# A change to a kernel

A Trainium2 kernel in raw Bass. Each change is traced through the code before it is run; then its result is given, and at the end why.

## The inputs

From the reference program:

~~~python
D_MODEL = 1024
BATCH = 1
SEQ = 1024
DEPTH = 1
EPS = 1e-6
NEG_INF = -1e30
A_HEADS = 8
A_HEAD_DIM = 64
A_WIDTH = A_HEADS * A_HEAD_DIM
DILATED_PATTERNS = ((128, 1), (512, 4), (2048, 16))
A_BLOCK = 64
REL_BUCKETS = 32
REL_MAX_DISTANCE = 1024
B_HEADS = 8
B_Q_LORA = 256
B_KV_LORA = 128
B_QK_NOPE = 64
B_QK_ROPE = 32
B_V_DIM = 64
B_WIDTH = B_HEADS * B_V_DIM
ROPE_THETA = 10000.0
B_Q_BLOCK = 128
MIX_WIDTH = A_WIDTH + B_WIDTH
IN_PROJ_WIDTH = 3 * A_WIDTH + B_Q_LORA + B_KV_LORA + B_QK_ROPE
N_GROUPS = 4
EXPERTS_PER_GROUP = 8
N_EXPERTS = N_GROUPS * EXPERTS_PER_GROUP
TOP_K_IN_GROUP = 2
EXPERT_FF = 256
MOE_BLOCK = 128
DEPTH_2 = 2
N_EVEN = (DEPTH_2 + 1) // 2
N_ODD = DEPTH_2 // 2
RET_HEADS = 4
RET_DK = 64
RET_DV = 128
RET_CHUNK = 128
ROPE_BASE = 10000.0
SB_HEADS = 8
SB_DH = 64
SB_BLOCK = 128
HG_HEADS = 4
HG_DK = 128
HG_DV = 128
HG_CHUNK = 16
LRU_WIDTH = 512
LRU_BLOCKS = 8
LRU_BW = LRU_WIDTH // LRU_BLOCKS
CONV_W = 4
LRU_C = 8.0
RET_QK = RET_HEADS * RET_DK
def setup_inputs(seed=0):
    out = dict(first_inputs(seed))
    for name, value in second_inputs(seed + 1).items():
        if name != "x":
            out[name + "_2"] = value
    return out
def setup_inputs(seed=0):
    import zlib
    import numpy as np
    out = dict(_drawn_inputs(seed))
    spreads = {}
    factors = {'b_router_group': 4.819,
     'b_router_expert': 5.334,
     'conv_b_2': 3.436,
     'lru_b_a_2': 61.721,
     'lru_b_x_2': 33.888,
     'post_norm_w_2': 2.67}
    for name, (base, spread) in spreads.items():
        noise = np.random.default_rng([zlib.crc32(name.encode()), seed]).standard_normal(out[name].shape)
        drawn = base * np.exp(spread * noise) if base else spread * noise
        out[name] = __import__('jax').numpy.asarray(drawn.astype(out[name].dtype))
    for name, factor in factors.items():
        out[name] = (out[name] * factor).astype(out[name].dtype)
    return out
~~~

## The kernel

This version passes the check below. Parts that the changes do not touch are left out, as marked.

~~~python
import math
from contextlib import ExitStack, contextmanager
import numpy as np
import concourse.bass as bass
from concourse import mybir
F32 = mybir.dt.float32
F32R = mybir.dt.float32r
U32 = mybir.dt.uint32
ALU = mybir.AluOpType
ACT = mybir.ActivationFunctionType
AX = mybir.AxisListType
P = 128
D = 1024
S = 1024
NT = S // P
# ... lines 16 to 25 left out
    def sem(self, name):
        s = self.nc.alloc_semaphore(name)
        self.sems.append(s)
        return s
@contextmanager
def stage(nc):
    st = Stage(nc)
# ... lines 33 to 42 left out
def product(pe, out, n, a, b, before=None):
# ... lines 44 to 49 left out
def project(nc, name, hT, nk, chunks, gain=None, also=None, ring=NT, nraw=2, beside=None, front=None):
# ... lines 51 to 74 left out
    with stage(nc) as st:
# ... lines 76 to 109 left out
        with nc.Block() as block:
# ... lines 111 to 148 left out
            def _(pe):
                for g, ch in enumerate(chunks):
# ... lines 151 to 155 left out
                    for j in range(groups(ch)):
# ... lines 157 to 169 left out
                        else:
                            c0 = (j // 2) * P
# ... lines 172 to 336 left out
    def __init__(self, nc, st, name, ident, width, loads, groups, hT=None, y_psum=None, post=None,
                 gate=None, expert_rows=None, keep=None, keep_normed=None, z_gain=None, ns=2,
                 junk_in_z=False):
# ... lines 340 to 361 left out
        self.tp = [st.ps(f"{name}_tp{u}", [P, width]) for u in range(self.nt)] if hT is not None else None
        sem = lambda n: st.sem(name + n)
# ... lines 364 to 370 left out
        self.turned, self.hi_ok, self.lo_ok = sem("_turned"), sem("_hi_ok"), sem("_lo_ok")
# ... lines 372 to 403 left out
        for c0, w, src in self.loads:
            sp.dma_start(self.x[:, u, c0:c0 + w], src(t)).then_inc(self.tile_in[u], 16)
        for c0, w, src in self.gate or []:
# ... lines 407 to 460 left out
        for n, (c0, w) in enumerate(self.groups):
# ... lines 462 to 572 left out
    for f, lag, eng in calls:
# ... lines 574 to 717 left out
        self.consts_in, self.mm, self.added, self.scaled, self.stored = (
            st.sem("bt_" + n) for n in ("in", "mm", "added", "scaled", "stored"))
# ... lines 720 to 771 left out
class Latent:
# ... lines 773 to 775 left out
        self.A, self.C, self.scr, self.ident, self.w = A, C, scr, ident, w
# ... lines 777 to 795 left out
        self.x_in = [st.sem(f"la_x_in{u}") for u in range(2)]
# ... lines 797 to 824 left out
    def load_first(self, sp):
        A = self.A
# ... lines 827 to 1049 left out
def dilated_attention(nc, ident, hT, bias, qk, v_src, near, apart, stat, beside):
# ... lines 1051 to 1055 left out
    with stage(nc) as st:
# ... lines 1057 to 1063 left out
        be = st.sb("aa_be", [P, 2, HN, QW])
# ... lines 1065 to 1077 left out
        pads_in, v0_in, v_in, stat_in, s_done, max_done, nm_done, p_done, turned, pT_ok, pv_done, o_done, edges, keys_ok = (
# ... lines 1079 to 1250 left out
class Merge:
# ... lines 1252 to 1254 left out
        self.st = st.sb("mg_st", [P, NT, 2, 2, 8])
# ... lines 1256 to 1258 left out
        self.st_in, self.a_in, self.d_ok, self.w_ok, self.step, self.c_ok, self.tile, self.stored = (
            st.sem("mg_" + n) for n in ("st_in", "a_in", "d_ok", "w_ok", "step", "c_ok", "tile", "stored"))
# ... lines 1261 to 1286 left out
    def rows(self, pool):
# ... lines 1288 to 1290 left out
        for t in range(NT):
# ... lines 1292 to 1295 left out
            pool.tensor_tensor(self.a[:, t, :], self.a[:, t, :], self.b[:, t, :], ALU.add).then_inc(self.tile, 1)
# ... lines 1297 to 1300 left out
def softmax_attention(nc, name, ident, heads, scale, q_src, k_src, v_src, out, rope, lead, merge=None):
# ... lines 1302 to 1306 left out
    with stage(nc) as st:
# ... lines 1308 to 1327 left out
        with nc.Block() as block:
# ... lines 1329 to 1370 left out
            def _(pool):
                def split_lo(u, done, hi):
                    def lo(dst, raw, n, total):
                        pool.tensor_tensor(dst, raw, dst.bitcast(F32), ALU.subtract).then_inc(lo_ok, n)
# ... lines 1375 to 1378 left out
                    pool.tensor_tensor(kl[:, u, :], kraw[:, u, :], kh[:, u, :].bitcast(F32),
                                       ALU.subtract).then_inc(lo_ok, 2)
# ... lines 1381 to 1462 left out
            def _(act):
                def split_hi(u, n):
                    dst, raw = ((qs, qraw), (kh, kraw), (rqs, rqraw))[n]
                    act.activation(dst[:, u, :], raw[:, u, :], ACT.Copy).then_inc(hi_ok, 1)
                if mg:
                    mg.scalar(act)
                def body(l, T):
                    if active(T, 2, total):
# ... lines 1471 to 1473 left out
                        act.activation(pT[:, m % 2, H:S], tps[:, H:S], ACT.Copy).then_inc(pT_b, 1)
# ... lines 1475 to 1553 left out
    c["before"] = np.concatenate([np.triu(np.ones((P, P)), 1), np.tile(pos, (P, 1)), row_of,
                                  np.tile(S * np.arange(1.0, 17), (P, 1))], 1).astype(np.float32)
# ... lines 1556 to 1579 left out
def route(nc, ident, hT, A, C, gates, idx, over, weights):
    with stage(nc) as st:
# ... lines 1582 to 1614 left out
        with nc.Block() as block:
            @block.sync
            def _(sp):
# ... lines 1618 to 1621 left out
                sp.dma_start(cst[:, :], C["router"].partition_broadcast(P)).then_inc(ins, 16)
                sp.dma_start(ltm[:, :], C["before"]).then_inc(ins, 16)
# ... lines 1624 to 1651 left out
            def _(act):
                for n in range(2):
                    act.wait_ge(lgT, n + 1)
                    act.activation(lt[:, n * BANK:(n + 1) * BANK], pt[0:NG + NE, n * BANK:(n + 1) * BANK], ACT.Copy).then_inc(lt_ok, 1)
# ... lines 1656 to 1660 left out
            def _(dve):
# ... lines 1662 to 1669 left out
                dve.tensor_tensor(ws[:, LO, :, :], wr[:, :, :], ws[:, HI, :, :].bitcast(F32), ALU.subtract).then_inc(split_ok, 1)
# ... lines 1671 to 1676 left out
                dve.tensor_tensor(g4[2][:, :, :], Lg, gm, ALU.subtract).then_inc(e_ready, 1)
# ... lines 1678 to 1688 left out
                def pick(src, mx, pm, eq, pri, hot):
# ... lines 1690 to 1693 left out
                    step(dve.tensor_tensor(hot, pri[:, :, :], pm[:, :].unsqueeze(2).to_broadcast(E8), ALU.is_equal))
                oh1, oh2 = oh[:, 0, :, :], oh[:, 1, :, :]
                pick(e32[1], c1[2], c1[3], e32[2], e32[3], oh1)
                step(dve.scalar_tensor_tensor(out=e32[5][:, :, :], in0=oh1, scalar=-4e30, in1=e32[1][:, :, :],
                                              op0=ALU.mult, op1=ALU.add))
                pick(e32[5], c1[4], c1[5], e32[6], e32[7], oh2)
                dve.tensor_tensor(c1[6][:, :], c1[4][:, :], c1[2][:, :], ALU.subtract).then_inc(e2_ready, 1)
                step(dve.tensor_tensor(M[:, :, :], oh1, oh2, ALU.add))
                step(dve.memset(cum[:, 0, :], 0.0))
                for t in range(NT):
                    ins_ = dve.tensor_tensor(cum[:, t + 1, :], cum[:, t, :], M[:, t, :], ALU.add)
# ... lines 1705 to 1712 left out
                step(dve.tensor_scalar(c1[9][:, :], c1[7][:, :], 1.0, None, ALU.add))
# ... lines 1714 to 1719 left out
                for j in range(1, 8):
                    step(dve.scalar_tensor_tensor(out=cnt[:, 1 + j, :], in0=cnt[:, 0, :], scalar=float(P * j), in1=cnt[:, j, :],
                                                  op0=ALU.is_gt, op1=ALU.add))
                nov, oend, obase = cnt[:, 8, :], cnt[:, 9, :], cnt[:, 10, :]
                step(dve.tensor_tensor_scan(oend, ones[:, 0:NE], nov, 0.0, ALU.mult, ALU.add))
                step(dve.tensor_tensor(obase, oend, nov, ALU.subtract))
                C8 = [P, 2, NT]
                place, low, tail, over_, key, inside, outside, row_in, row_out = (c[:, :, :] for c in c2)
                step(dve.scalar_tensor_tensor(out=e32[9][:, :, :], in0=obase.unsqueeze(1).to_broadcast(E8), scalar=float(S),
                                              in1=pr[:, 0:NT * NE].rearrange("p (t e) -> p t e", t=NT), op0=ALU.mult, op1=ALU.add))
                step(dve.tensor_tensor(sel[:, :, :, :], oh[:, :, :, :], e32[9][:, :, :].unsqueeze(1).to_broadcast([P, 2, NT, NE]),
# ... lines 1731 to 1735 left out
                for c in range(2):
                    dve.tensor_tensor(at[:, c, :, :], ltm[:, P:2 * P].unsqueeze(1).to_broadcast([P, NT, P]),
                                      low[:, c, :].unsqueeze(2).to_broadcast([P, NT, P]), ALU.is_equal).then_inc(at_ok, 1)
                step(dve.tensor_tensor(tail, place, low, ALU.subtract))
                step(dve.tensor_scalar(pu[:, 2, :, :], pu[:, 0, :, :], S - P, None, ALU.bitwise_and))
                step(dve.tensor_copy(over_, pu[:, 2, :, :]))
                step(dve.scalar_tensor_tensor(out=key, in0=over_, scalar=7.0, in1=tail, op0=ALU.mult, op1=ALU.add))
# ... lines 1743 to 1745 left out
                step(dve.tensor_tensor(row_out, row_of, row_in, ALU.subtract))
                step(dve.tensor_tensor(eq[:, :, :, :], ltm[:, 2 * P + 16:].unsqueeze(1).unsqueeze(1).to_broadcast([P, 2, NT, NB - NE]),
                                       key.unsqueeze(3).to_broadcast([P, 2, NT, NB - NE]), ALU.is_equal))
                dve.tensor_tensor(col[:, :, :, 0:NE], oh[:, :, :, :], row_in.unsqueeze(3).to_broadcast([P, 2, NT, NE]),
                                  ALU.mult).then_inc(col_ok, 1)
                dve.tensor_tensor(col[:, :, :, NE:], eq[:, :, :, :], row_out.unsqueeze(3).to_broadcast([P, 2, NT, NB - NE]),
                                  ALU.mult).then_inc(col_ok, 1)
                step(dve.tensor_tensor(ovb[:, :, :], oend.unsqueeze(1).to_broadcast([P, NOV, NE]),
                                       cst[:, 2 * NE:].unsqueeze(2).to_broadcast([P, NOV, NE]), ALU.is_le))
# ... lines 1755 to 1759 left out
                step(dve.tensor_scalar(dst[:, :], pd[:, 0:NB], float(FAR), None, ALU.add))
                step(dve.tensor_scalar(up[:, :], dst[:, :], float(S), float(S), ALU.is_ge, ALU.mult))
                step(dve.tensor_tensor(idx[:, 0, :], dst[:, :], up[:, :], ALU.subtract))
# ... lines 1763 to 1767 left out
NW, ND, NX = 3, 4, 3
# ... lines 1769 to 1784 left out
def experts(nc, ident, xn, A, hT, idx, y, over, weights):
# ... lines 1786 to 1790 left out
    with stage(nc) as st:
# ... lines 1792 to 1798 left out
        tp = st.ps("ex_tp", [P, D])
# ... lines 1800 to 1802 left out
        x_in = [st.sem(f"ex_x_in{s}") for s in range(NX)]
        w_hi, w_lo, turned, x_hi, x_lo, gu_ok, sig_ok, hh_ok, h2_ok, hturned, hT_ok, dn_ok, ob_a, ob_b = (
            st.sem("ex_" + n) for n in ("w_hi", "w_lo", "turned", "x_hi", "x_lo", "gu_ok", "sig_ok", "hh_ok", "h2_ok",
                                        "hturned", "hT_ok", "dn_ok", "ob_a", "ob_b"))
        stored = [st.sem(f"ex_stored{s}") for s in range(2)]
        f_idx, f_w, f_x, f_turned, f_xT, f_gu, f_sig, f_hh, f_h2, f_hturned, f_hT, f_dn, f_ob, f_stored, free, passed = (
            st.sem("fx_" + n) for n in ("idx", "w_in", "x_in", "turned", "xT_ok", "gu_ok", "sig_ok", "hh_ok", "h2_ok", "hturned",
                                        "hT_ok", "dn_ok", "ob_ok", "stored", "free", "passed"))
        f_gug, f_hTs = gu[0], hTs[:, 0, :, :]
        f_xTs = ob[:, 1, :].rearrange("p (k n) -> p k n", k=8)
        def further(eng, body):
            n = eng.value_load(over[0:1, NOV:NOV + 1], min_val=0, max_val=NOV)
            with eng.Fori(1, NOV) as j:
                with eng.If(n > j):
                    body(j)
        with nc.Block() as block:
# ... lines 1819 to 1838 left out
            def _(pool):
                for s in range(BLOCKS + 4):
                    if s < BLOCKS:
                        if s >= NX:
                            pool.wait_ge(turned, s - NX + 1)
                        pool.indirect_dma_start(xg[:, s % NX, :], None, xn, bass.IndirectOffsetOnAxis(ap=idx[:, 0, s:s + 1], axis=0),
                                                bounds_check=S - 1, oob_is_err=False).then_inc(x_in[s % NX], 16)
# ... lines 1846 to 1870 left out
            def _(pe):
                for s in range(BLOCKS + 2):
# ... lines 1873 to 1880 left out
                    if s < BLOCKS:
                        pe.wait_ge(x_in[s % NX], 16 * (s // NX + 1))
                        if s >= 1:
                            pe.wait_ge(x_lo, s)
                        for k in range(8):
                            mm = pe.transpose(tp[:, k * P:(k + 1) * P], xg[:, s % NX, k * P:(k + 1) * P], ident[:, :])
                        mm.then_inc(turned, 1)
# ... lines 1888 to 1907 left out
                def body(j):
                    pe.wait_ge(f_x, j * 16)
                    for k in range(8):
                        mm = pe.transpose(tp[:, k * P:(k + 1) * P], xg[:, 0, k * P:(k + 1) * P], ident[:, :])
# ... lines 1912 to 1931 left out
            def _(act):
                for s in range(BLOCKS + 2):
                    b = s - 2
                    if b >= 0:
# ... lines 1936 to 1938 left out
                        act.activation(hTs[:, b % 2, :, :].rearrange("p k n -> p (k n)"), tph[:, 0:2 * P], ACT.Copy).then_inc(hT_ok, 1)
                    if s < BLOCKS:
# ... lines 1941 to 1943 left out
                        for g in range(2):
                            act.activation(split(s, HI)[:, :, g, :], raw[:, s % NW, g, :].rearrange("p (k n) -> p k n", k=8),
                                           ACT.Copy).then_inc(w_hi, 1)
                            if g == 0:
                                act.wait_ge(turned, s + 1)
                                act.activation(xT[:, s % 2, HI, :, :].rearrange("p k n -> p (k n)"), tp[:, :], ACT.Copy).then_inc(x_hi, 1)
# ... lines 1950 to 1954 left out
                    if b >= 0:
# ... lines 1956 to 1958 left out
                        act.activation(ob[:, b % 2, 0:BANK], dn[:, 0:BANK], ACT.Copy).then_inc(ob_a, 1)
                def body(j):
# ... lines 1961 to 1963 left out
                    act.activation(f_hTs.rearrange("p k n -> p (k n)"), tph[:, 0:2 * P], ACT.Copy).then_inc(f_hT, 1)
                further(act, body)
            @block.vector
            def _(dve):
                for s in range(BLOCKS + 2):
                    if s < BLOCKS:
                        for g in range(2):
                            dve.wait_ge(w_hi, 2 * s + g + 1)
                            dve.tensor_tensor(split(s, LO)[:, :, g, :], raw[:, s % NW, g, :].rearrange("p (k n) -> p k n", k=8),
                                              split(s, HI)[:, :, g, :].bitcast(F32), ALU.subtract).then_inc(w_lo, 1)
                            if g == 0:
                                dve.wait_ge(x_hi, s + 1)
                                dve.tensor_tensor(xT[:, s % 2, LO, :, :].rearrange("p k n -> p (k n)"), tp[:, :],
                                                  xT[:, s % 2, HI, :, :].rearrange("p k n -> p (k n)").bitcast(F32),
                                                  ALU.subtract).then_inc(x_lo, 1)
# ... lines 1979 to 1993 left out
                def body(j):
                    dve.wait_ge(f_turned, j)
                    dve.tensor_copy(f_xTs.rearrange("p k n -> p (k n)"), tp[:, :]).then_inc(f_xT, 1)
# ... lines 1997 to 2004 left out
def moe(nc, A, C, scr, ident, hT):
    with ExitStack() as ctx:
        gates = ctx.enter_context(nc.sbuf_tensor("gates", [P, NT, 2], F32))
        idx = ctx.enter_context(nc.sbuf_tensor("row_of_slot", [P, 2, NB], U32))
        over = ctx.enter_context(nc.sbuf_tensor("over", [P, NOV + 1], U32))
        with stage(nc) as st:
            weights = ExpertWeights(st, A)
            route(nc, ident, hT, A, C, gates, idx, over, weights)
            experts(nc, ident, scr["xn"], A, hT, idx, scr["y"], over, weights)
        even_projection(nc, A, scr, hT, lambda st, spare: (
            Rows(nc, st, "e0", ident, D, [(0, D, lambda t: rows(scr["x1"], t))], [(0, D)], hT=hT,
                 expert_rows=(scr["y"], gates), post=A["g_final"], keep=scr["x2"]), None))
SCRATCH.update(x1=(S, D), xn=(S, D), y=(2 * S, D), x2=(S, D))
RH, RDV = 4, 128
def retention(nc, ident, rows_in, C, out):
    QK = 2 * RH
    def by_parity(ap, q):
        return ap.rearrange("p (j q n) -> p j q n", q=2, n=P)[:, :, q, :]
    with stage(nc) as st:
        x = st.sb("re_x", [P, 4, 1024])
        cs = st.sb("re_cs", [P, NT, 64])
        t1, t2, t3, t4 = (st.sb(f"re_t{i}", [P, 2, QK, 32]) for i in range(4))
        rot = st.sb("re_rot", [P, 4, QK, 64])
        dec = st.sb("re_dec", [P, 4, QK, 64])
        rowdec = st.sb("re_rowdec", [P, QK])
        dmat = st.sb("re_dmat", [P, RH * P])
        gch = st.sb("re_gch", [P, 2])
        qkT = st.sb("re_qkT", [P, 2, 6, P])
        sc = st.sb("re_sc", [P, 2, RH * P])
        state = st.sb("re_state", [P, 2, 2, RDV])
        ob = st.sb("re_ob", [P, 2, RH * RDV])
        tp = [st.ps(f"re_tp{i}", [P, BANK]) for i in range(2)]
# ... lines 2037 to 2078 stand in the diff
                    if s < NT:
                        u = s % 2
                        pe.wait_ge(rotated, 2 * (s + 1))
                        if s >= 1:
                            pe.wait_ge(T_ok, 2 * s)
                        r = rot[:, s % 4, :, :].rearrange("p h d -> p (h d)")
                        d = dec[:, s % 4, :, :].rearrange("p h d -> p (h d)")
                        for j in range(4):
                            pe.transpose(tp[0][:, j * P:(j + 1) * P], r[:, j * P:(j + 1) * P], ident[:, :])
                        pe.wait_ge(decayed, s + 1)
                        for j in range(2):
                            mm = pe.transpose(tp[1][:, j * P:(j + 1) * P], d[:, j * P:(j + 1) * P], ident[:, :])
                        mm.then_inc(turned, 1)
                    if s >= 1:
                        t = s - 1
                        u = t % 2
                        v = x[:, t % 4, 512:1024].rearrange("p (h n) -> p h n", n=RDV)
                        if t >= 1:
                            pe.wait_ge(state_ok, 2 * t + 1)
                        for h in range(RH):
                            p0, j = 64 * (h % 2), h // 2
                            mm = pe.matmul(kv[p0:p0 + 64, j * RDV:(j + 1) * RDV], dec[:, t % 4, RH + h, :], v[:, h, :],
                                           start=True, stop=True, skip_group_check=True)
                        mm.then_inc(kv_ok, 1)
                        pe.wait_ge(sc_ok, 2 * (t + 1))
                        pe.wait_ge(state_ok, 2 * t + 1)
                        if t >= 1:
                            pe.wait_ge(ob_ok, 2 * t)
                        for h in range(RH):
                            p0, j = 64 * (h % 2), h // 2
                            o = ops[h % 2][:, j * RDV:(j + 1) * RDV]
                            pe.matmul(o, sc[:, u, h * P:(h + 1) * P], v[:, h, :], start=True, stop=False)
                            mm = pe.matmul(o, qkT[p0:p0 + 64, u, 4 + j, :], state[p0:p0 + 64, u, j, :], start=False, stop=True)
                        mm.then_inc(o_ok, 1)
                    if s < NT:
                        u = s % 2
                        pe.wait_ge(T_ok, 2 * (s + 1))
                        if s >= 1:
                            pe.wait_ge(sc_ok, 2 * s)
                        for h in range(RH):
                            p0, j = 64 * (h % 2), h // 2
                            mm = pe.matmul(sps[h % 2][:, j * P:(j + 1) * P], qkT[p0:p0 + 64, u, 2 + j, :], qkT[p0:p0 + 64, u, j, :],
                                           start=True, stop=True)
                        mm.then_inc(s_ok, 1)
            @block.vector
            def _(dve):
                def decay(t):
                    dve.wait_ge(rotated, 2 * (t + 1))
                    if t >= 4:
                        dve.wait_ge(turned, t - 3)
# ... lines 2129 to 2147 stand in the diff
                        dve.wait_ge(kv_ok, t + 1)
                        dve.wait_ge(state_ok, 2 * t + 1)
                        if t >= 1:
                            dve.wait_ge(o_ok, t)
                        for j in range(2):
                            dve.scalar_tensor_tensor(out=state[:, 1 - u, j, :], in0=state[:, u, j, :], scalar=gch[:, j:j + 1],
                                                     in1=kv[:, j * RDV:(j + 1) * RDV], op0=ALU.mult, op1=ALU.add).then_inc(state_ok, 1)
                    if s < NT:
                        u = s % 2
                        dve.wait_ge(s_ok, s + 1)
                        for q in range(2):
                            dve.tensor_tensor(by_parity(sc[:, u, :], q), sps[q][:, 0:2 * P].rearrange("p (j n) -> p j n", j=2),
# ... lines 2160 to 2167 stand in the diff
                    for q in range(2):
                        act.activation(by_parity(ob[:, u, :], q), ops[q][:, 0:2 * P].rearrange("p (j n) -> p j n", j=2),
                                       ACT.Copy).then_inc(ob_ok, 1)
                    act.wait_ge(ob_ok, 2 * (t + 1))
                    act.dma_start(rows(out, t), ob[:, u, :]).then_inc(stored[u], 16)
                act.wait_ge(stored[0], 64)
                act.wait_ge(stored[1], 64)
def stick_breaking(nc, ident, heads, qkT_in, v_in_d, C, out):
    T8, DV = NT, 64
    total = heads * T8
    widths = [(i + 1) * P for i in range(T8)]
    with stage(nc) as st:
        qraw, kraw = (st.sb("sb_" + n, [P, 2, S]) for n in ("qraw", "kraw"))
        qs, kh, kl = (st.sb("sb_" + n, [P, 2, S], F32R) for n in ("qs", "kh", "kl"))
        v = st.sb("sb_v", [P, 2, NT, DV])
        be = st.sb("sb_be", [P, 4, S])
        pr = st.sb("sb_pr", [P, 2, S + 1])
        w = st.sb("sb_w", [P, 4, S])
        wT = st.sb("sb_wT", [P, 2, S])
        ones = st.sb("sb_ones", [P, S])
        masks = st.sb("sb_masks", [P, 2, P])
        far = st.sb("sb_far", [P, P], F32R)
        eye = st.sb("sb_eye", [P, P], F32R)
        o = st.sb("sb_ob", [P, 2, NT, DV])
        sps = [st.ps(f"sb_s{s}", [P, S]) for s in range(2)]
        tps = st.ps("sb_t", [P, S])
        ops = [st.ps(f"sb_op{s}", [P, BANK]) for s in range(2)]
        raw_in = [st.sem(f"sb_raw_in{s}") for s in range(2)]
        v_in = [st.sem(f"sb_v_in{s}") for s in range(2)]
        stored = [st.sem(f"sb_stored{s}") for s in range(2)]
        (consts_in, ones_ok, far_ok, hi_ok, lo_ok, z_ok, om_ok, be_ok, pr_ok, w_ok, turned_a, turned_b,
         wT_a, wT_b, pv_done, o_done) = (
            st.sem("sb_" + n) for n in ("consts", "ones_ok", "far_ok", "hi_ok", "lo_ok", "z_ok", "om_ok", "be_ok",
# ... lines 2201 to 2204 left out
        with nc.Block() as block:
            @block.sync
            def _(sp):
# ... lines 2208 to 2221 left out
                sp.dma_start(masks[:, :, :], C["strict"]).then_inc(consts_in, 16)
# ... lines 2223 to 2240 left out
            def _(pe):
                pe.wait_ge(far_ok, 2)
                def body(l, T):
                    if active(T, 0, total):
# ... lines 2245 to 2248 left out
                        for c0 in range(0, widths[i], BANK):
                            cc = slice(c0, min(widths[i], c0 + BANK))
# ... lines 2251 to 2286 left out
            def _(act):
                def split_hi(u, n_in):
                    act.wait_ge(raw_in[u], n_in)
                    act.activation(qs[:, u, :], qraw[:, u, :], ACT.Copy).then_inc(hi_ok, 4)
                    act.activation(kh[:, u, :], kraw[:, u, :], ACT.Copy).then_inc(hi_ok, 4)
                split_hi(0, 64)
                def body(l, T):
# ... lines 2294 to 2300 left out
                    if active(T, 3, total):
# ... lines 2302 to 2304 left out
                        if b > a:
                            reached(act, pv_done, T - 4)
                            act.activation(wT[:, m % 2, a * P:b * P], tps[:, a * P:b * P], ACT.Copy).then_inc(wT_b, 1)
# ... lines 2308 to 2315 left out
            def _(dve):
                def split_lo(u, n_hi):
                    dve.wait_ge(hi_ok, n_hi)
                    dve.tensor_tensor(qs[64:P, u, :], qraw[64:P, u, :], qs[64:P, u, :].bitcast(F32), ALU.subtract).then_inc(lo_ok, 4)
                    dve.tensor_tensor(kl[:, u, :], kraw[:, u, :], kh[:, u, :].bitcast(F32), ALU.subtract).then_inc(lo_ok, 4)
# ... lines 2321 to 2323 left out
                dve.wait_ge(consts_in, 16)
# ... lines 2325 to 2363 left out
def hgrn2(nc, ident, fT_in, v_in, C, out, beside):
# ... lines 2365 to 2371 left out
    with stage(nc) as st:
# ... lines 2373 to 2397 left out
        (consts_in, ones_ok, k_ok, az_ok, ez_ok, ln_ok, lf_ok, b_ok, df_ok, ex_ok, qk_ok, dl_ok, eb_ok, el_ok, qb_ok, kb_ok,
         s_ok, ms_ok, sT_ok, cross_ok, halves_ok, bm_ok, turned, kr_ok, o_ok, kv_ok, state_ok, ob_ok, state0) = (
            st.sem("hg_" + n) for n in ("consts", "ones_ok", "k_ok", "az_ok", "ez_ok", "ln_ok", "lf_ok", "b_ok", "df_ok", "ex_ok",
                                        "qk_ok", "dl_ok", "eb_ok", "el_ok", "qb_ok", "kb_ok", "s_ok", "ms_ok", "sT_ok", "cross_ok", "halves_ok", "bm_ok", "turned",
                                        "kr_ok", "o_ok", "kv_ok", "state_ok", "ob_ok", "state0"))
# ... lines 2403 to 2417 left out
        with nc.Block() as block:
            @block.sync
            def _(sp):
# ... lines 2421 to 2426 left out
                def load_qv(h):
                    u = h % 2
                    if h >= 2:
                        sp.wait_ge(o_ok, NT * (h - 1))
                        sp.wait_ge(kv_ok, NT * (h - 1))
# ... lines 2432 to 2439 left out
                sp.dma_start(mask[:, :, :], C["levels"]).then_inc(consts_in, 16)
# ... lines 2441 to 2443 left out
                for h in range(HH):
# ... lines 2445 to 2447 left out
                    sp.wait_ge(ob_ok, NT * (h + 1))
# ... lines 2449 to 2452 left out
            def _(act):
                def logs(h, part):
                    fh = f[:, h % 2, :]
                    if part == 0:
                        act.wait_ge(f_in[h % 2], 16 * (h // 2 + 1))
                        if h >= 2:
                            act.wait_ge(s_ok, NT * (h - 1))
# ... lines 2460 to 2474 left out
                def prep(n, part):
                    if part == 0:
# ... lines 2477 to 2479 left out
                        act.activation(bm[:, :], b[:, :], ACT.Copy).then_inc(bm_ok, 1)
# ... lines 2481 to 2486 left out
                    if part == 3:
                        act.wait_ge(b_ok, UC * (n + 1))
                        if n >= 2:
                            act.wait_ge(state_ok, UC * (n - 1))
# ... lines 2491 to 2496 left out
                def step(G):
                    if G < NG_:
                        act.wait_ge(s_ok, G + 1)
                        if G >= 2:
                            act.wait_ge(o_ok, G - 1)
                        act.activation(cross[0:HB, G % 2, :], xps[0:HB, 0:HB], ACT.Copy).then_inc(cross_ok, 1)
                        act.wait_ge(turned, G + 1)
                        if G >= 2:
                            act.wait_ge(kv_ok, G - 1)
                        act.activation(kr[:, G % 2, :], tps[:, 0:P], ACT.Copy).then_inc(kr_ok, 1)
                    if G >= 1:
# ... lines 2508 to 2510 left out
                        act.wait_ge(o_ok, G)
                        act.activation(ob[:, h % 2, c, :], ops[:, 0:P], ACT.Copy).then_inc(ob_ok, 1)
# ... lines 2513 to 2520 left out
            def _(pool):
                def prep(n, part):
                    if part == 0:
                        pool.wait_ge(qv_in[n // 2 % 2], 64 * (n // 4 + 1))
                        pool.wait_ge(k_ok, n // 2 + 1)
                        if n >= 2:
                            pool.wait_ge(s_ok, UC * (n - 1))
# ... lines 2528 to 2533 left out
                    if part == 3:
                        if n >= 2:
                            pool.wait_ge(o_ok, UC * (n - 1))
                            pool.wait_ge(turned, UC * (n - 1))
# ... lines 2538 to 2551 left out
            def _(dve):
                dve.memset(ones[:, :], 1.0).then_inc(ones_ok, 1)
                dve.wait_ge(ones_ok, 1)
                def prep(n, part):
                    if part == 0:
                        dve.wait_ge(ln_ok, n // 2 + 1)
                        dve.scalar_tensor_tensor(out=lf[:, :], in0=of_unit(f, n), scalar=0.0,
                                                 in1=ln[:, n % 2 * U:(n % 2 + 1) * U], op0=ALU.min,
                                                 op1=ALU.subtract).then_inc(lf_ok, 1)
# ... lines 2561 to 2563 left out
                        for c in range(UC):
                            cc = slice(c * P, (c + 1) * P)
                            dve.tensor_tensor_scan(b[:, cc], ones[:, :], lf[:, cc], 0.0, ALU.mult, ALU.add).then_inc(b_ok, 1)
                        dve.wait_ge(b_ok, UC * (n + 1))
                        dve.wait_ge(bm_ok, n + 1)
                    for l in LEVELS_OF[part]:
# ... lines 2570 to 2574 left out
                        dve.tensor_tensor(dv[:, :, 0, :], mid, bv[:, :, 0, :], ALU.subtract).then_inc(df_ok, 1)
                        dve.tensor_tensor(dv[:, :, 1, :], bv[:, :, 1, :], mid, ALU.subtract).then_inc(df_ok, 1)
                    if part == 3:
# ... lines 2578 to 2581 left out
                        dve.tensor_tensor(dl[:, :].rearrange("p (n m) -> p n m", m=P), last, bc,
                                          ALU.subtract).then_inc(dl_ok, 1)
                def step(G):
                    if G == 0:
                        dve.wait_ge(consts_in, 16)
                    if G < NG_:
                        dve.wait_ge(s_ok, G + 1)
# ... lines 2589 to 2591 left out
                        if G >= 2:
                            dve.wait_ge(o_ok, G - 1)
                        dve.reduce_sum(sT[:, G % 2, :], ms[:, G % 2, :, :].rearrange("p l n -> p n l"), AX.X).then_inc(sT_ok, 1)
                    if G >= 1:
                        n, h, c, cc = chunk(G - 1)
                        dve.wait_ge(kv_ok, G)
                        if c == 0:
                            dve.wait_ge(state0, h + 1)
                        if G >= 2:
                            dve.wait_ge(state_ok, G - 1)
                            dve.wait_ge(o_ok, G - 1)
                        dve.wait_ge(eb_ok, n + 1)
                        dve.scalar_tensor_tensor(out=state[:, (c + 1) % 2, :], in0=state[:, c % 2, :],
                                                 scalar=eb[:, n % 2, cc.stop - 1:cc.stop], in1=kvs[:, 0:P],
                                                 op0=ALU.mult, op1=ALU.add).then_inc(state_ok, 1)
                    if G % NT == 0 and G < NG_:
                        if G:
                            dve.wait_ge(state_ok, G)
# ... lines 2610 to 2612 left out
            def _(pe):
                for G in range(NG_ + 1):
                    if G < NG_:
# ... lines 2616 to 2632 left out
                        pe.matmul(xps[0:HB, 0:HB], qk[:, n % 2, 0, lo], qk[:, n % 2, 0, hi], start=True, stop=True).then_inc(s_ok, 1)
                        if G >= 1:
                            pe.wait_ge(kr_ok, G)
                        pe.transpose(tps[:, 0:P], kb[:, n % 2, cc], ident[:, :]).then_inc(turned, 1)
                    if G >= 1:
                        n, h, c, cc = chunk(G - 1)
                        pe.wait_ge(kr_ok, G)
                        if G >= 2:
                            pe.wait_ge(state_ok, G - 1)
                        pe.matmul(kvs[:, 0:P], kr[:, (G - 1) % 2, :], vv[:, h % 2, c, :], start=True, stop=True).then_inc(kv_ok, 1)
                        if c == 0:
                            pe.wait_ge(state0, h + 1)
                        if G >= 2:
                            pe.wait_ge(ob_ok, G - 1)
# ... lines 2647 to 2654 left out
                        pe.matmul(ops[HB:P, 0:P], cross[:, u, :], vv[:, h % 2, c, :], start=False, stop=True,
                                  skip_group_check=True).then_inc(o_ok, 1)
class Lru:
    NTI = 4
    def __init__(self, nc, st, A, src, out, landed):
# ... lines 2660 to 2669 left out
        (self.consts_in, self.cleared, self.e_ok, self.d, self.conv, self.mm, self.r_ok, self.ig_ok, self.u1_ok, self.c8_ok, self.a_ok,
         self.th_ok, self.m2_ok, self.mu_ok, self.sg_ok, self.gs_ok, self.pads, self.wab_in, self.hg_ok, self.g_in, self.kept) = (
            st.sem("lr_" + n) for n in ("consts", "cleared", "e_ok", "step", "conv", "mm", "r_ok", "ig_ok", "u1_ok", "c8_ok", "a_ok", "th_ok",
                                        "m2_ok", "mu_ok", "sg_ok", "gs_ok", "pads", "wab_in", "hg_ok", "g_in", "kept"))
        self.x_in = [st.sem(f"lr_x_in{u}") for u in range(2)]
        self.steps = 0
    def load_x(self, sp, t):
# ... lines 2677 to 2680 left out
        sp.dma_start(self.x[:, t % 2, 4:S + 4], self.src[t * P:(t + 1) * P, :]).then_inc(self.x_in[t % 2], 16)
# ... lines 2682 to 2690 left out
    def sync(self, sp, g):
        if g == 0:
            slow = dict(allow_slow_non_contiguous=True)
            A = self.A
            for j in range(4):
                sp.dma_start(self.cw[:, :, j], A["conv_w_2"][0, j, :].rearrange("(t p) -> p t", p=P), **slow).then_inc(self.consts_in, 16)
            for dst, name in ((self.cb, "conv_b_2"), (self.ba, "lru_b_a_2"), (self.bx, "lru_b_x_2"), (self.lam, "lru_lambda_2")):
                sp.dma_start(dst[:, :], A[name][0].rearrange("(t p) -> p t", p=P), **slow).then_inc(self.consts_in, 16)
# ... lines 2699 to 2763 left out
    def vector(self, dve, g, j):
# ... lines 2765 to 2771 left out
        if g == 0 and j == 2:
            dve.wait_ge(self.consts_in, 16 * 8)
# ... lines 2774 to 2794 left out
        if j == 0:
            u = t % 2
            dve.wait_ge(self.x_in[u], 16 * (t // 2 + 1))
# ... lines 2798 to 2800 left out
            dve.tensor_scalar(cv, src[0], self.cw[:, t, 0:1], self.cb[:, t:t + 1], ALU.mult, ALU.add).then_inc(self.conv, 1)
            for i, (o, z) in enumerate(((xc, cv), (cv, xc), (xc, cv)), 1):
                dve.wait_ge(self.conv, 4 * t + i)
                dve.scalar_tensor_tensor(out=o, in0=src[i], scalar=self.cw[:, t, i:i + 1], in1=z, op0=ALU.mult,
                                         op1=ALU.add).then_inc(self.conv, 1)
# ... lines 2806 to 2809 left out
        elif j == 5:
# ... lines 2811 to 2813 left out
            dve.scalar_tensor_tensor(out=xc, in0=cv, scalar=1.0, in1=xc, op0=ALU.add, op1=ALU.mult).then_inc(self.m2_ok, 1)
# ... lines 2815 to 2825 left out
class LruParts:
# ... lines 2827 to 2831 left out
    def hi(self, act, t):
        act.wait_ge(self.raw_in, 16)
        act.activation(self.hT[:, HI, 4 + t, :], self.hT[:, LO, 4 + t, :].bitcast(F32), ACT.Copy).then_inc(self.hi_ok, 1)
    def lo(self, pool, t):
        pool.wait_ge(self.hi_ok, t + 1)
        pool.tensor_tensor(self.hT[:, LO, 4 + t, :], self.hT[:, LO, 4 + t, :].bitcast(F32), self.hT[:, HI, 4 + t, :].bitcast(F32),
                           ALU.subtract).then_inc(self.lo_ok, 1)
# ... lines 2839 to 2848 left out
def second(nc, A, C, scr, ident, hT, out):
# ... lines 2850 to 2868 left out
SCRATCH.update(erows=(S, 1536), sqkT=(1024, S), srows=(S, 1024), ret=(S, 512), stick=(S, 512), x3=(S, D),
               oT=(2048, S), orows=(S, 1024), hc=(S, 512), lrT=(512, S))
def build(nc, A, C, out):
    scr = {n: nc.dram_tensor("scr_" + n, s, F32, kind="Internal").ap() for n, s in SCRATCH.items()}
    with ExitStack() as ctx:
        ident = ctx.enter_context(nc.sbuf_tensor("ident", [P, P], F32))
        hT = ctx.enter_context(nc.sbuf_tensor("hT", [P, 2, 8, S], F32R))
# ... lines 2876 to 2879 left out
def kernel(**inputs):
# ... lines 2881 to 2883 left out
    arrays, A, C = {}, {}, {}
    for name, v in inputs.items():
# ... lines 2886 to 2889 left out
        A[name] = nc.dram_tensor("in_" + name, v.shape, F32, kind="ExternalInput").ap()
    for name, v in constants().items():
        arrays["const_" + name] = v
        C[name] = nc.dram_tensor("const_" + name, v.shape, F32, kind="ExternalInput").ap()
# ... lines 2894 to 2897 left out
~~~

## The check

Each version is built for the chip and then run in the instruction-level simulator with its race detector on. The run must end, and the outputs must be finite and agree with the reference within bounds. A version can fail by a data race, a semaphore race, a deadlock, NaN or inf, wrong values, a read of memory that it has not written, or a refusal by the build. The simulator fills memory that was never written with NaN and refuses most reads of bytes that still belong to an earlier tile.

## Change 1, to the kernel above

~~~diff
--- before.py
+++ after.py
@@ -2037,42 +2037,48 @@
         sps = [st.ps(f"re_s{i}", [P, BANK]) for i in range(2)]
         ops = [st.ps(f"re_o{i}", [P, BANK]) for i in range(2)]
         kv = st.ps("re_kv", [P, BANK])
-        consts_in, m1, rotated, decayed, turned, T_ok, s_ok, sc_ok, o_ok, kv_ok, state_ok, ob_ok = (
-            st.sem("re_" + n) for n in ("consts", "m1", "rotated", "decayed", "turned", "T_ok", "s_ok", "sc_ok", "o_ok", "kv_ok",
+        cs_in, consts_in, m1, m2, rotated, decayed, turned, T_ok, s_ok, sc_ok, o_ok, kv_ok, state_ok, ob_ok = (
+            st.sem("re_" + n) for n in ("cs_in", "consts", "m1", "m2", "rotated", "decayed", "turned", "T_ok", "s_ok", "sc_ok", "o_ok", "kv_ok",
                                         "state_ok", "ob_ok"))
         x_in = [st.sem(f"re_x_in{u}") for u in range(4)]
         stored = [st.sem(f"re_stored{u}") for u in range(2)]
         with nc.Block() as block:
             @block.sync
             def _(sp):
-                sp.dma_start(cs[:, :, :], C["ret_cs"].rearrange("(t p) n -> p t n", p=P)).then_inc(consts_in, 16)
+                sp.dma_start(x[:, 0, :], rows_in[0:P, 0:1024]).then_inc(x_in[0], 16)
+                sp.dma_start(cs[:, :, :], C["ret_cs"].rearrange("(t p) n -> p t n", p=P)).then_inc(cs_in, 16)
                 sp.dma_start(rowdec[:, :], C["ret_rowdec"]).then_inc(consts_in, 16)
                 sp.dma_start(dmat[:, :], C["ret_decay"]).then_inc(consts_in, 16)
                 sp.dma_start(gch[:, :], C["ret_gchunk"]).then_inc(consts_in, 16)
-                for t in range(NT):
+                for t in range(1, NT):
                     if t >= 4:
                         sp.wait_ge(kv_ok, t - 3)
                         sp.wait_ge(o_ok, t - 3)
-                        sp.wait_ge(m1, 4 * (t - 3))
+                        sp.wait_ge(m1, 2 * (t - 3))
+                        sp.wait_ge(m2, 2 * (t - 3))
                     sp.dma_start(x[:, t % 4, :], rows_in[t * P:(t + 1) * P, 0:1024]).then_inc(x_in[t % 4], 16)
+            def rotate(eng, t, products, step, op, c0, a, b):
+                u = t % 2
+                eng.wait_ge(x_in[t % 4], 16 * (t // 4 + 1))
+                if t >= 4:
+                    eng.wait_ge(turned, t - 3)
+                    eng.wait_ge(decayed, t - 3)
+                xv = x[:, t % 4, 0:512].rearrange("p (h d) -> p h d", d=64)
+                c = cs[:, t, 0:32].unsqueeze(1).to_broadcast([P, QK, 32])
+                s = cs[:, t, 32:64].unsqueeze(1).to_broadcast([P, QK, 32])
+                even, odd = xv[:, :, 0:32], xv[:, :, 32:64]
+                first, second = ((even, c), (odd, s)) if c0 == 0 else ((even, s), (odd, c))
+                eng.tensor_tensor(a[:, u, :, :], first[0], first[1], ALU.mult).then_inc(products, 1)
+                eng.tensor_tensor(b[:, u, :, :], second[0], second[1], ALU.mult).then_inc(products, 1)
+                eng.wait_ge(products, 2 * (t + 1))
+                eng.tensor_tensor(rot[:, t % 4, :, c0:c0 + 32], a[:, u, :, :], b[:, u, :, :], op).then_inc(step, 1)
             @block.gpsimd
             def _(pool):
-                pool.wait_ge(consts_in, 64)
+                pool.wait_ge(cs_in, 16)
                 for t in range(NT):
-                    u = t % 2
-                    pool.wait_ge(x_in[t % 4], 16 * (t // 4 + 1))
-                    if t >= 4:
-                        pool.wait_ge(turned, t - 3)
-                        pool.wait_ge(decayed, t - 3)
-                    xv = x[:, t % 4, 0:512].rearrange("p (h d) -> p h d", d=64)
-                    c = cs[:, t, 0:32].unsqueeze(1).to_broadcast([P, QK, 32])
-                    s = cs[:, t, 32:64].unsqueeze(1).to_broadcast([P, QK, 32])
-                    for o, a, b in ((t1, 0, c), (t2, 1, s), (t3, 0, s), (t4, 1, c)):
-                        pool.tensor_tensor(o[:, u, :, :], xv[:, :, 32 * a:32 * a + 32], b, ALU.mult).then_inc(m1, 1)
-                    pool.wait_ge(m1, 4 * (t + 1))
-                    pool.tensor_tensor(rot[:, t % 4, :, 0:32], t1[:, u, :, :], t2[:, u, :, :], ALU.subtract).then_inc(rotated, 1)
-                    pool.tensor_tensor(rot[:, t % 4, :, 32:64], t3[:, u, :, :], t4[:, u, :, :], ALU.add).then_inc(rotated, 1)
-                    pool.wait_ge(rotated, 2 * (t + 1))
+                    rotate(pool, t, m1, rotated, ALU.subtract, 0, t1, t2)
+                    if t >= 1:
+                        pool.wait_ge(rotated, 2 * t)
             @block.tensor
             def _(pe):
                 for s in range(NT + 1):
@@ -2129,19 +2135,20 @@
                         dve.wait_ge(kv_ok, t - 3)
                     dve.tensor_tensor(dec[:, t % 4, :, :], rot[:, t % 4, :, :], rowdec[:, :].unsqueeze(2).to_broadcast([P, QK, 64]),
                                       ALU.mult).then_inc(decayed, 1)
+                def turn_odd(t):
+                    rotate(dve, t, m2, rotated, ALU.add, 32, t3, t4)
                 dve.memset(state[:, 0, :, :], 0.0).then_inc(state_ok, 1)
-                dve.wait_ge(consts_in, 64)
+                dve.wait_ge(cs_in, 16)
+                turn_odd(0)
+                dve.wait_ge(consts_in, 48)
                 decay(0)
+                turn_odd(1)
                 for s in range(NT + 1):
                     if s < NT:
-                        u = s % 2
-                        dve.wait_ge(turned, s + 1)
-                        if s >= 2:
-                            dve.wait_ge(o_ok, s - 1)
-                        dve.tensor_copy(qkT[:, u, 0:4, :].rearrange("p j n -> p (j n)"), tp[0][:, :]).then_inc(T_ok, 1)
-                        dve.tensor_copy(qkT[:, u, 4:6, :].rearrange("p j n -> p (j n)"), tp[1][:, 0:2 * P]).then_inc(T_ok, 1)
                         if s + 1 < NT:
                             decay(s + 1)
+                        if s + 2 < NT:
+                            turn_odd(s + 2)
                     if s >= 1:
                         t = s - 1
                         u = t % 2
@@ -2160,8 +2167,18 @@
                                               by_parity(dmat[:, :], q), ALU.mult).then_inc(sc_ok, 1)
             @block.scalar
             def _(act):
+                def turn_back(s):
+                    u = s % 2
+                    act.wait_ge(turned, s + 1)
+                    if s >= 2:
+                        act.wait_ge(o_ok, s - 1)
+                    act.activation(qkT[:, u, 0:4, :].rearrange("p j n -> p (j n)"), tp[0][:, :], ACT.Copy).then_inc(T_ok, 1)
+                    act.activation(qkT[:, u, 4:6, :].rearrange("p j n -> p (j n)"), tp[1][:, 0:2 * P], ACT.Copy).then_inc(T_ok, 1)
+                turn_back(0)
                 for t in range(NT):
                     u = t % 2
+                    if t + 1 < NT:
+                        turn_back(t + 1)
                     act.wait_ge(o_ok, t + 1)
                     if t >= 2:
                         act.wait_ge(stored[u], 16 * (t // 2))
~~~

### Trace

1. The hunks in order:
   - Semaphores: adds `cs_in` and `m2`.
   - Sync: the load of `x[:, 0, :]` moves first. `cs` now signals `cs_in`, so `consts_in` counts three loads (48). The reuse guard of `x` becomes `m1 >= 2*(t-3)` and `m2 >= 2*(t-3)`.
   - `rotate`: one helper for half a rotation. It touches `t1..t4` at slot `t % 2` and `rot` at slot `t % 4`.
   - Pool: runs only columns 0:32, through `t1`, `t2`, `m1`, `rotated`, with a delayed wait `rotated >= 2*t`.
   - Vector: `turn_odd(t)` runs columns 32:64, through `t3`, `t4`, `m2`, `rotated`. The copies from `tp` to `qkT` leave this engine.
   - Scalar: `turn_back(s)` makes those copies and increments `T_ok`.

2. Are the constants present before use? Both rotating engines run `wait_ge(cs_in, 16)`, which is the full count of the single `cs` load. Vector then waits `consts_in, 48` before `decay(0)`, the first use of `rowdec`, and `dmat` and `gch` are read later still. Three loads of 16 make 48, so only the full total can meet it. `x[:, 0, :]` is guarded by `x_in[0] >= 16`. This part is ordered.

3. Is the reuse of `x` safe? For t=4, Sync needs `kv_ok >= 1`, `o_ok >= 1`, `m1 >= 2` and `m2 >= 2`. Each product semaphore has one producing engine and rises by 2 per tile. ScalarE, VectorE and GpSimd queues are strict FIFO by the Trainium skill's PSUM page, so `m1 = 2` covers tile 0's two Pool products and `m2 = 2` the two Vector ones. For t=7 the values are 8 and 8, tiles 0 to 3. That closes it.

4. Do the moved copies hold?
   - `turn_back(0)` waits `turned >= 1`. PE refills `tp` at s=1 only after `T_ok >= 2`, and at s=7 after 14.
   - `qkT` slot 0 is rewritten by `turn_back(2)` after `o_ok >= 1`, which follows tile 0's score matmuls and its output matmuls in PE order (MATMULs complete in program order).
   - `T_ok` has Scalar as its only producer, and PE waits `2*(s+1)` before scores.
   - ScalarE may read PSUM, and each output is SBUF.

5. Is there a circular wait? For the middle trip s=2, Vector runs `decay(3)` and then `turn_odd(4)`. The latter needs the load of x tile 4, hence `o_ok >= 1`. That comes from PE's s=1, which needs `sc_ok >= 2` from Vector's s=0, `state_ok >= 1` from the memset and `T_ok >= 2` from `turn_back(0)`. All precede it. Scalar at t=1 waits in `turn_back(2)` for `turned >= 3`. PE reaches that in s=2 after `T_ok >= 4` (`turn_back(1)`, already run) and `decayed >= 3` (Vector's s=1). At the end, `turn_odd(7)` runs at s=5 and needs `o_ok >= 4`, from PE's s=4. `turn_back(7)` runs at t=6, and t=7 makes no further call. No cycle appears.

6. What does `rotated` mean with two producers? Pool's `rotate(t)` increments it once after writing `rot[:, t % 4, :, 0:32]`. Vector's `turn_odd(t)` increments it once after writing columns 32:64. Consumers wait for the sum: PE has `pe.wait_ge(rotated, 2 * (s + 1))` and `decay` has `dve.wait_ge(rotated, 2 * (t + 1))`. For tile 0 that is 2, intended as Pool 0 plus Vector 0.

7. Can Pool alone supply the 2?
   - Trip t=0: products, `m1 >= 2`, subtraction, `rotated` +1. The trailing wait is skipped, because `if t >= 1` is false.
   - Trip t=1: `x_in[1] >= 16`. The `turned` and `decayed` waits are skipped below t=4. Products, `m1 >= 4`, subtraction, `rotated` +1. The value is now 2 from Pool alone.
   - Only then comes `pool.wait_ge(rotated, 2)`, which its own two increments meet.
   
   Nothing in `rotate(1)` on Pool waits for anything Vector has done. Engines are unsynchronized except through semaphores, by the Trainium skill's overview. So Pool 0 plus Pool 1 is a permitted way to reach 2 while Vector 0 is pending.

8. What follows at PE? Its s=0 wait passes at 2, and it transposes `r` from `rot[:, 0, :, :]`, both halves. In the order of step 7 columns 32:64 are unwritten. The later `pe.wait_ge(decayed, 1)` comes after the four transposes into `tp[0]`, so it does not cover them. PE has no `m2` wait either.

9. Does `decay(0)` close it on Vector itself? Vector issues `turn_odd(0)` before `decay(0)`, yet the skill's VectorE page says the drain does not make a same-engine read-after-write safe. The wait for 2 can again be met by Pool 0 and Pool 1 while Vector's sum is still writing. The hole is the same.

10. Can Vector run ahead in the opposite way? `turn_odd(1)` stands after `decay(0)`, whose wait needs 2, and Vector alone has given 1. Pool 0 must therefore have arrived, and Vector cannot substitute for it. So `t1`/`t2` slot 0 is safe from `rotate(2)`: `rotated >= 2` always includes Pool 0. The fault is one-sided.

11. Does it persist in a middle tile? Take tile 3, threshold 8. Pool may issue `rotate(4)` once `rotated >= 6`, which Pool 0..3 plus Vector 0..1 satisfy; with Vector 2 that is 7. For t=4 it also needs `turned >= 1` and `decayed >= 1`, which leave this lead open. Pool 4 brings the value to 8 without Vector 3. At the last tile the threshold is 16, the total of 8+8, so there it is unambiguous. The defect exists for tiles 0 to 6.

12. Weighing: steps 2 to 5 close. The first fault met is the wait `rotated >= 2`, which Pool 0 + Vector 0 or Pool 0 + Pool 1 can meet. On likely timing Vector's half arrives early and the values could come out right, but the ambiguity is in the program on every schedule, and the race detector is on. The data race on `rot` columns 32:64 is its consequence. The forecast is a semaphore race on `rotated`, with a data race as the second possibility.

Verdict before the run: it fails with a semaphore race (chance of passing: 6 in 100).

### Result

The version failed with a semaphore race.

~~~text
SemaphoreRace: Pool (I-13675) increments semaphore 104:re_rotated from 3 to 4 and is not ordered after DVE (I-13978)'s wait for it >= 2, which can be met by DVE (I-13975) (incremented it to 1) and also by this update: on hardware the wait may pass after either.
~~~

## Trying a fix

Steps 7 and 9 found it. The wait for 2 is `decay(0)` (DVE I-13978); DVE I-13975 is `turn_odd(0)`'s increment to 1; Pool I-13675, from 3 to 4, is a later Pool tile's increment. Each half needs its own semaphore, and every wait its own per-tile count.

~~~diff
--- before.py
+++ after.py
@@ -2038,6 +2038,6 @@
         ops = [st.ps(f"re_o{i}", [P, BANK]) for i in range(2)]
         kv = st.ps("re_kv", [P, BANK])
-        cs_in, consts_in, m1, m2, rotated, decayed, turned, T_ok, s_ok, sc_ok, o_ok, kv_ok, state_ok, ob_ok = (
-            st.sem("re_" + n) for n in ("cs_in", "consts", "m1", "m2", "rotated", "decayed", "turned", "T_ok", "s_ok", "sc_ok", "o_ok", "kv_ok",
+        cs_in, consts_in, m1, m2, rotated, rot_odd, decayed, turned, T_ok, s_ok, sc_ok, o_ok, kv_ok, state_ok, ob_ok = (
+            st.sem("re_" + n) for n in ("cs_in", "consts", "m1", "m2", "rotated", "rot_odd", "decayed", "turned", "T_ok", "s_ok", "sc_ok", "o_ok", "kv_ok",
                                         "state_ok", "ob_ok"))
         x_in = [st.sem(f"re_x_in{u}") for u in range(4)]
@@ -2079,5 +2079,5 @@
                     rotate(pool, t, m1, rotated, ALU.subtract, 0, t1, t2)
                     if t >= 1:
-                        pool.wait_ge(rotated, 2 * t)
+                        pool.wait_ge(rotated, t)
             @block.tensor
             def _(pe):
@@ -2085,5 +2085,6 @@
                     if s < NT:
                         u = s % 2
-                        pe.wait_ge(rotated, 2 * (s + 1))
+                        pe.wait_ge(rotated, s + 1)
+                        pe.wait_ge(rot_odd, s + 1)
                         if s >= 1:
                             pe.wait_ge(T_ok, 2 * s)
@@ -2130,5 +2131,6 @@
             def _(dve):
                 def decay(t):
-                    dve.wait_ge(rotated, 2 * (t + 1))
+                    dve.wait_ge(rotated, t + 1)
+                    dve.wait_ge(rot_odd, t + 1)
                     if t >= 4:
                         dve.wait_ge(turned, t - 3)
@@ -2137,5 +2139,5 @@
                                       ALU.mult).then_inc(decayed, 1)
                 def turn_odd(t):
-                    rotate(dve, t, m2, rotated, ALU.add, 32, t3, t4)
+                    rotate(dve, t, m2, rot_odd, ALU.add, 32, t3, t4)
                 dve.memset(state[:, 0, :, :], 0.0).then_inc(state_ok, 1)
                 dve.wait_ge(cs_in, 16)
~~~

`rotated` then rises by one per tile on Pool and `rot_odd` by one per tile on Vector, so `s + 1` and `t + 1` name exact tiles. Pool's wait for `t` still covers the reader of the `t1`/`t2` slot written next, and `decay(t)` covers `t3`/`t4` before `turn_odd(t + 2)`. One more semaphore is taken. A hidden second fault in the moved copies remains possible, but their counts appear to close. Chance of passing: 88 in 100.

The patched version passed the check.

The pass confirms that separate counts close the reported fault and that the moved copies hold in the check; the patched version was not run on a chip. The patch cures the fault: `rotated` and `rot_odd` each have one producer. It takes one more semaphore and keeps the whole of the change's split. Separate semaphores are a choice and not a need, as the try has it: one shared semaphore would also satisfy the rule below if Pool waited for `2 * (t + 1)` before tile `t + 1`, since Pool's next increment would then follow both increments of tile `t`, and by step 10 Vector cannot run ahead; that was not run. PE's wait was mended along with `decay`'s, each into two waits; no run tested the mending of either alone.

## Why change 1 failed

The rule is that of the simulator's semaphore check: an increment that a wait for at least a count did not count is safe when it is ordered after the wait, or after the increments that the wait counted. Before the change Pool alone incremented `rotated`, in queue order, so 2 had one meaning. After it, Pool's increment for a later tile is ordered neither after `decay(0)`'s wait nor after the `turn_odd(0)` increment that the wait counted.

A chip could be harmed: PE could read columns 32:64 before Vector's sum is written, since engines are unsynchronized except by semaphores, and so could `decay`, by step 9. Not run.

The trace in hindsight. The forecast was right, by the right cause. Step 7 decided it, and step 9 named the wait that the message reports. Step 11's middle case holds: Pool 0..4 and Vector 0..2 make 5 + 3 = 8, the threshold of tile 3, and Pool's earlier wait for 6 permits it. The same wait on PE, step 8, is not named by the message, and its unwritten read was not seen in a run. The second possibility, the data race on `rot` columns 32:64, was not reported either; the patched version excludes it, since both readers wait on `rot_odd`. Its pass also agrees with steps 2 to 5 in the simulator.

To carry over. When work of one engine is split over two that increment the same semaphore, check whether one of them, by running a tile ahead, can stand in for an increment of the other that a consumer's wait is meant to count, alone as in step 7 or together with earlier increments as in step 11. Where all the increments are equal, as here, a wait for the sum shows that each has contributed only where the order of the increments rules this out, or where the count needs every increment.
